# A change to a kernel

A Trainium2 kernel in Tile. Each change is traced through the code before it is run; then its result is given, and at the end why.

## The inputs

From the reference program:

~~~python
D_MODEL = 1024
BATCH = 1
SEQ = 256
DEPTH = 2
CHUNK = 64
D_FF = 4096
LN_EPS = 1e-5
NORM_EPS = 1e-6
H_A = 4
DK_A = 128
DV_A = 128
CONV_K = 4
A_QK = H_A * DK_A
A_V = H_A * DV_A
H_B = 4
D_B = 128
B_PREV = 8
REL_CLIP = 128
B_W = H_B * D_B
H_C = 8
HKV_C = 2
G_C = H_C // HKV_C
D_C = 64
WINDOW = 128
C_PREV = WINDOW // CHUNK
C_Q = H_C * D_C
C_KV = HKV_C * D_C
N_BRANCH = 3
IN_SPLITS = (A_QK, A_QK, A_V, H_A, H_A, A_V, B_W, B_W, B_W, C_Q, C_KV, C_KV)
D_IN = sum(IN_SPLITS)
kernel_name = 'hybrid_chunk_streaming_block'
_drawn_inputs = setup_inputs
def setup_inputs(seed: int = 0) -> dict:
    key = jax.random.key(seed)
    keys = list(jax.random.split(key, 32))
    f32 = jnp.float32
    L, D = DEPTH, D_MODEL
    sub_scale = (8.0 * DEPTH) ** -0.25
    def nrm(shape, scale):
        return jax.random.normal(keys.pop(), shape, f32) * scale
    def gain(shape):
        return 1.0 + nrm(shape, 0.02)
    x = nrm((BATCH, SEQ, D), 1.0)
    ln1_g = gain((L, D))
    ln1_b = nrm((L, D), 0.02)
    w_ff1_in = nrm((L, D, 2 * D_FF), D ** -0.5)
    w_ff1_out = nrm((L, D_FF, D), D_FF ** -0.5 * sub_scale)
    w_in = nrm((L, D, D_IN), D ** -0.5)
    b_in = nrm((L, D_IN), 0.02)
    conv_w = nrm((L, CONV_K, 2 * A_QK + A_V), CONV_K ** -0.5)
    a_log = jnp.log(jax.random.uniform(keys.pop(), (L, H_A), f32, 1.0, 16.0))
    dt = jnp.exp(jax.random.uniform(keys.pop(), (L, H_A), f32, math.log(1e-3), math.log(1e-1)))
    dt_bias = dt + jnp.log(-jnp.expm1(-dt))
    gdn_norm_g = gain((L, DV_A))
    rel_bias = nrm((L, H_B, CHUNK + REL_CLIP), 0.1)
    sinks = nrm((L, H_C), 0.5)
    w_gate = nrm((L, D, N_BRANCH * D), D ** -0.5)
    b_gate = nrm((L, N_BRANCH * D), 0.02)
    w_br_a = nrm((L, A_V, D), A_V ** -0.5 * sub_scale)
    w_br_b = nrm((L, B_W, D), B_W ** -0.5 * sub_scale)
    w_br_c = nrm((L, C_Q, D), C_Q ** -0.5 * sub_scale)
    w_out = nrm((L, D, D), D ** -0.5 * sub_scale)
    ln2_g = gain((L, D))
    ln2_b = nrm((L, D), 0.02)
    w_ff2_in = nrm((L, D, 2 * D_FF), D ** -0.5)
    w_ff2_out = nrm((L, D_FF, D), D_FF ** -0.5 * sub_scale)
    ln3_g = gain((L, D))
    ln3_b = nrm((L, D), 0.02)
    return {'x': x, 'ln1_g': ln1_g, 'ln1_b': ln1_b, 'w_ff1_in': w_ff1_in, 'w_ff1_out': w_ff1_out,
            'w_in': w_in, 'b_in': b_in, 'conv_w': conv_w, 'a_log': a_log, 'dt_bias': dt_bias,
            'gdn_norm_g': gdn_norm_g, 'rel_bias': rel_bias, 'sinks': sinks, 'w_gate': w_gate,
            'b_gate': b_gate, 'w_br_a': w_br_a, 'w_br_b': w_br_b, 'w_br_c': w_br_c, 'w_out': w_out,
            'ln2_g': ln2_g, 'ln2_b': ln2_b, 'w_ff2_in': w_ff2_in, 'w_ff2_out': w_ff2_out,
            'ln3_g': ln3_g, 'ln3_b': ln3_b}
def setup_inputs(seed=0):
    import zlib
    import numpy as np
    out = dict(_drawn_inputs(seed))
    spreads = {}
    factors = {'b_in': 8.0,
     'a_log': 3.836,
     'gdn_norm_g': 41.926,
     'rel_bias': 8.0,
     'sinks': 35.649,
     'b_gate': 8.0,
     'w_br_b': 2.682}
    for name, (base, spread) in spreads.items():
        noise = np.random.default_rng([zlib.crc32(name.encode()), seed]).standard_normal(out[name].shape)
        drawn = base * np.exp(spread * noise) if base else spread * noise
        out[name] = jnp.asarray(drawn.astype(out[name].dtype))
    for name, factor in factors.items():
        out[name] = (out[name] * factor).astype(out[name].dtype)
    return out
~~~

## The kernel

This version passes the check below.

~~~python
import numpy as np
import concourse.bacc as _bacc
import concourse.bass as bass
import concourse.tile as tile
from concourse import mybir
from concourse.bass_utils import run_bass_kernel_spmd
F32 = mybir.dt.float32
F32R = mybir.dt.float32r
AF = mybir.ActivationFunctionType
ALU = mybir.AluOpType
AX = mybir.AxisListType
L = 2
D = 1024
S = 256
DFF = 4096
CH = 64
ALPHA = (2.0 * L) ** 0.25
NG1 = 648
NG2 = 29
NG2P = 14
C_ID, C_SU, C_ON, C_INC, C_STR, C_LV, C_ABS, C_EYE = 0, 128, 256, 512, 576, 640, 768, 1152
NCONST = 1408
P_B2, P_BG, P_CW, P_NG = 0, 29, 53, 101
NPAR = 102
R_AL, R_DT, R_SK, R_B1 = 0, 4, 8, 16
NROW = 16 + NG1
def _constants():
    c = np.zeros((128, NCONST), np.float32)
    p = np.arange(128)
    same = (p[:, None] // CH) == (p[None, :] // CH)
    c[:, C_ID:C_ID + 128] = np.eye(128)
    c[:, C_SU:C_SU + 128] = same & (p[:, None] > p[None, :])
    c[0:64, C_ON:C_ON + 128] = 1.0
    c[64:128, C_ON + 128:C_ON + 256] = 1.0
    i = np.arange(CH)
    c[:, C_INC:C_INC + 64] = i[None, :] >= (p[:, None] % CH)
    c[:, C_STR:C_STR + 64] = i[None, :] > (p[:, None] % CH)
    for n, s in enumerate((16, 32)):
        r, q = p[:, None] % CH, i[None, :]
        m = (r // (2 * s) == q // (2 * s)) & ((r // s) % 2 == 0) & ((q // s) % 2 == 1)
        c[:, C_LV + 64 * n:C_LV + 64 * n + 64] = m
    k0 = np.arange(128)
    k1 = np.arange(256)
    for col, q, k in ((0, p, k0), (128, p + 128, k1)):
        dc = q[:, None] // CH - k[None, :] // CH
        d = np.abs(q[:, None] - k[None, :]).astype(np.float32)
        c[:, C_ABS + col:C_ABS + col + len(k)] = np.where((dc >= 0) & (dc <= 2), d, 1e30)
    c[:, C_EYE:C_EYE + 256] = np.eye(16).reshape(1, 256)
    return c
def _g2_columns():
    r = np.arange(128)
    t = []
    for h in range(4):
        t += [512 + 128 * h + r, 128 * h + r]
    t += [1024 + 128 * h + r for h in range(4)]
    t += [1544 + 128 * h + r for h in range(4)]
    for h in range(4):
        t += [2056 + 128 * h + r, 2568 + 128 * h + r]
    t += [4104 + r]
    for g in range(4):
        t += [3592 + ((r // 64) * 4 + g) * 64 + r % 64]
    return np.concatenate(t)
def _g1_columns():
    return np.concatenate([np.arange(1536, 1544), np.arange(4232, 4360), np.arange(3080, 3592)])
class Ring:
    def __init__(self, nc, pool):
        self.nc = nc
        self.pool = pool
    def tile(self, n=2048):
        return self.pool.tile([128, n], F32, tag="raw", name="raw")
    def half(self, raw, w, tags=("hi", "lo")):
        nc = self.nc
        hi = self.pool.tile([128, w], F32R, tag=tags[0], name="hi")
        lo = self.pool.tile([128, w], F32R, tag=tags[1], name="lo")
        nc.scalar.activation(out=hi, in_=raw, func=AF.Copy)
        nc.vector.tensor_tensor(out=lo, in0=raw, in1=hi.bitcast(F32), op=ALU.subtract)
        return hi, lo
    def chunk(self, src, n=2048, w=1024, tags=None):
        raw = self.tile(n)
        self.last = self.nc.sync.dma_start(out=raw, in_=src)
        return [self.half(raw[:, j * w:j * w + w], w, tags[j] if tags else ("hi", "lo")) for j in range(n // w)]
RING = ("hi", "lo")
EXTRA = (("kd", "vn"), ("oa", "vz"))
OTHER = (("ob0", "ob1"), ("oc0", "oc1"))
NLAST = 6
NFIRST = 3
TAIL = 3
class Build:
    def __init__(self, nc, tc, pool, psum, dram, a):
        self.nc, self.tc, self.pool, self.psum, self.a = nc, tc, pool, psum, a
        self.ring = Ring(nc, pool)
        self.con = pool.tile([128, NCONST], F32, name="con")
        self.nh = pool.tile([128, 16], F32, name="nh")
        nc.vector.memset(self.nh, -0.5)
        self.en = pool.tile([128, 8], F32, name="en")
        nc.vector.memset(self.en, float(np.e))
        self.dram = [dram.tile([128, 512], F32, tag=f"d{i}", name=f"d{i}") for i in range(3)]
        self.ident = self.con[:, C_ID:C_ID + 128]
        self.xh = pool.tile([128, 8, S], F32R, name="xh")
        self.xl = pool.tile([128, 8, S], F32R, name="xl")
        self.xs = [[x[:, k] for k in range(8)] for x in (self.xh, self.xl)]
        self.x = pool.tile([128, 2, D], F32, name="x")
    def tl(self, shape, tag, dt=F32):
        return self.pool.tile(shape, dt, tag=tag, name=tag)
    def ps(self, shape, tag):
        return self.psum.tile(shape, F32, tag=tag, name=tag)
    def split(self, hi, lo, src, scale=1.0):
        nc = self.nc
        nc.scalar.activation(out=hi, in_=src, func=AF.Copy, scale=scale)
        if scale == 1.0:
            nc.vector.tensor_tensor(out=lo, in0=src, in1=hi.bitcast(F32), op=ALU.subtract)
        else:
            nc.vector.scalar_tensor_tensor(out=lo, in0=src, scalar=scale, in1=hi.bitcast(F32), op0=ALU.mult, op1=ALU.subtract)
    def first(self, wi):
        nc = self.nc
        nc.scalar.activation(out=self.tl([128, 16], "pq"), in_=self.nh, func=AF.Silu)
        x0 = self.tl([128, 8, S], "kq")
        raw = [self.ring.tile() for j in range(2)]
        for k in range(8):
            j, c = k // 4, slice(k % 4 * 512, k % 4 * 512 + 512)
            nc.sync.dma_start(out=x0[:, k], in_=self.a["xT"][:, k])
            nc.sync.dma_start(out=raw[j][:, c], in_=wi[j][:, c])
        ps = [self.ps([128, S], "acc") for n in range(4)]
        hl = None
        for k in range(8):
            self.split(self.xh[:, k], self.xl[:, k], x0[:, k])
            if k % 2 == 0:
                hl = [self.tl([128, 2, 4, 128], n, F32R) for n in RING]
            c = slice(k % 4 * 512, k % 4 * 512 + 512)
            self.split(hl[0][:, k % 2], hl[1][:, k % 2], raw[k // 4][:, c].rearrange("p (n c) -> p n c", n=4))
            for n in range(4):
                self.mm3(ps[n], hl[0][:, k % 2, n], hl[1][:, k % 2, n], self.xh[:, k], self.xl[:, k], k == 0, k == 7)
        return ps
    def second(self):
        nc = self.nc
        nc.sync.dma_start(out=self.con, in_=self.a["con"])
        for t in range(2):
            nc.sync.dma_start(out=self.x[:, t], in_=self.a["x"][t * 128:(t + 1) * 128, :])
        self.residual()
    def third(self):
        nc = self.nc
        z = self.tl([128, 512], "sq")
        nc.vector.memset(z, 0.0)
        for i in (1, 2):
            nc.sync.dma_start(out=self.dram[i], in_=z)
    def residual(self):
        for t in range(2):
            self.nc.gpsimd.tensor_scalar(out=self.x[:, t], in0=self.x[:, t], scalar1=ALPHA, scalar2=None, op0=ALU.mult)
    def mm3(self, out, wh, wl, xh, xl, start, stop):
        mm = self.nc.tensor.matmul
        mm(out, wh, xh, start=start, stop=False)
        mm(out, wh, xl, start=False, stop=False)
        mm(out, wl, xh, start=False, stop=stop)
    def wide(self, out, w, xh, xl, nk):
        n = 0
        for hi, lo in w:
            for o in range(0, hi.shape[1], 128):
                ct, k = divmod(n, nk)
                self.mm3(out[:, ct], hi[:, o:o + 128], lo[:, o:o + 128], xh[k], xl[k], k == 0, k == nk - 1)
                n += 1
    def rows(self, acc, t, g, w, start, stop, hs=(0, 1)):
        mm = self.nc.tensor.matmul
        c = slice(t * 128, t * 128 + 128)
        n = acc[0].shape[1]
        for i, (x, y) in enumerate(((g[0], w[0]), (g[0], w[1]), (g[1], w[0]))):
            for h in hs:
                mm(acc[h], x[:, c], y[:, h * n:h * n + n], start=start and i == 0, stop=stop and i == 2)
    def finish(self, acc, gs, ws, scale, gb, last, start=False):
        n = len(ws)
        for t in range(2):
            for i in range(n - TAIL):
                self.rows(acc[t], t, gs[i], ws[i], start and i == 0, False)
            for h in range(2):
                for i in range(n - TAIL, n):
                    self.rows(acc[t], t, gs[i], ws[i], False, i == n - 1, (h,))
            self.norm(t, acc[t], scale, gb, last)
        if not last:
            self.residual()
    def ffn(self, wi, wo, lnp, first, last):
        nc = self.nc
        if not first:
            lng = self.load_ln(lnp)
        acc = None
        g = []
        def gate(gg, gate, up):
            s = self.tl(list(gg.shape), "cv")
            nc.scalar.activation(out=s, in_=gate, func=AF.Silu)
            nc.vector.tensor_tensor(out=gg, in0=s, in1=up, op=ALU.mult)
        n0 = 2 if first else NFIRST
        if first:
            ps = self.first(wi)
            for u in range(2):
                gg = self.tl([128, S], "th")
                gate(gg, ps[2 * u], ps[2 * u + 1])
                t = self.tl([128, 2, S], "g", F32R)
                self.split(t[:, 0], t[:, 1], gg)
                g.append((t[:, 0], t[:, 1]))
        else:
            tags = (OTHER + (RING,) * 4)[:2 * n0]
            ws, ps = [], []
            for u in range(n0):
                ws.append(self.ring.chunk(wi[u], tags=tags[2 * u:2 * u + 2]))
                ps.append(self.ps([128, 2, S], "acc" if u < 2 else "mm"))
                g.append(self.tl([128, 2, S], "g", F32R))
            for t in range(2):
                c = slice(t * 128, t * 128 + 128)
                for u in range(n0):
                    for k in range(8):
                        hi, lo = [w[:, (k % 4) * S:(k % 4) * S + S] for w in ws[u][k // 4]]
                        self.mm3r(ps[u][:, t], self.xs[0][k][:, c], self.xs[1][k][:, c], hi, lo, k == 0, k == 7)
                    gg = self.tl([128, 128], "th")
                    gate(gg, ps[u][:, t, 0:128], ps[u][:, t, 128:256])
                    tp = self.ps([128, 128], "sm")
                    nc.tensor.transpose(tp, gg, self.ident)
                    self.split(g[u][:, 0, c], g[u][:, 1, c], tp)
            g = [(t[:, 0], t[:, 1]) for t in g]
        for u in range(n0, 32):
            w = self.ring.chunk(wi[u])
            if first and u in (6, 8, 10):
                with self.tc.issue_after(self.ring.last.ins):
                    if u == 6:
                        self.second()
                    elif u == 8:
                        self.third()
                    else:
                        lng = self.load_ln(lnp, nc.sync)
            ps = self.ps([128, 2, S], "mm")
            self.wide(ps, w, self.xs[0], self.xs[1], 8)
            gg = self.tl([128, S], "th")
            gate(gg, ps[:, 0], ps[:, 1])
            t = self.tl([128, 2, S], "g", F32R)
            self.split(t[:, 0], t[:, 1], gg)
            g.append((t[:, 0], t[:, 1]))
            j = u // 2 - 1
            if u % 2 == 1 and u >= 3 and 2 * j < 32 - NLAST:
                if acc is None:
                    acc = [[self.ps([128, 512], "acc") for h in range(2)] for t in range(2)]
                for i, w in enumerate(self.ring.chunk(wo[j])):
                    for t in range(2):
                        self.rows(acc[t], t, g[2 * j + i], w, j == 0 and i == 0, False)
        tags = (EXTRA + (RING,) * 4)[:NLAST]
        ws = []
        for n in range(NLAST // 2):
            ws += self.ring.chunk(wo[16 - NLAST // 2 + n], tags=tags[2 * n:2 * n + 2])
        self.finish(acc, g[32 - NLAST:], ws, 0.5, lng, last)
    def mm3r(self, out, xh, xl, wh, wl, start, stop):
        mm = self.nc.tensor.matmul
        mm(out, xh, wh, start=start, stop=False)
        mm(out, xh, wl, start=False, stop=False)
        mm(out, xl, wh, start=False, stop=stop)
    def load_ln(self, lnp, q=None):
        gb = self.tl([128, 2, D], "kq")
        for i in range(2):
            (q or self.nc.gpsimd).dma_start(out=gb[:, i], in_=lnp[i].partition_broadcast(128))
        return gb
    def norm(self, t, acc, scale, gb, last):
        nc = self.nc
        y = self.x[:, t]
        st = self.tl([128, 2, 6], "st")
        hs = [slice(h * 512, h * 512 + 512) for h in range(2)]
        for h, c in enumerate(hs):
            nc.vector.scalar_tensor_tensor(out=y[:, c], in0=acc[h], scalar=scale, in1=y[:, c], op0=ALU.mult, op1=ALU.add)
            nc.vector.bn_stats(out=st[:, h], in_=y[:, c])
        mv = self.tl([128, 2], "mv")
        nc.vector.bn_aggr(out=mv, in_=st)
        ve = self.tl([128, 1], "ve")
        nc.vector.tensor_scalar(out=ve, in0=mv[:, 1:2], scalar1=1e-5, scalar2=None, op0=ALU.add)
        rs = self.tl([128, 1], "rs")
        nc.gpsimd.tensor_tensor(out=rs, in0=ve, in1=self.nh[:, 0:1], op=ALU.pow)
        for h, c in enumerate(hs):
            nc.vector.scalar_tensor_tensor(out=y[:, c], in0=y[:, c], scalar=mv[:, 0:1], in1=gb[:, 0, c], op0=ALU.subtract, op1=ALU.mult)
        for h, c in enumerate(hs):
            nc.vector.scalar_tensor_tensor(out=y[:, c], in0=y[:, c], scalar=rs, in1=gb[:, 1, c], op0=ALU.mult, op1=ALU.add)
            if last:
                nc.sync.dma_start(out=self.a["out"][t * 128:(t + 1) * 128, c], in_=y[:, c])
                continue
            tp = self.ps([128, 4, 128], "sm")
            for k in range(4):
                nc.tensor.transpose(tp[:, k], y[:, h * 512 + k * 128:h * 512 + k * 128 + 128], self.ident)
            k = slice(4 * h, 4 * h + 4)
            q = slice(t * 128, t * 128 + 128)
            self.split(self.xh[:, k, q], self.xl[:, k, q], tp)
    def pow(self, out, in_, n):
        self.nc.gpsimd.tensor_tensor(out=out, in0=in_, in1=self.nh[:, 0:n], op=ALU.pow)
    def diagonal(self, d, i):
        return bass.AP(d.tensor, d.offset + (i // 4) * 64 * 512 + (i % 4) * (16 * 512 + 16), [[64, 8], [512, 16], [1, 16]])
    def exp8(self, out, in_):
        self.nc.gpsimd.tensor_tensor(out=out, in0=self.en.rearrange("p (t h) -> p t h", t=2), in1=in_, op=ALU.pow)
    def mixer(self, l):
        nc, a = self.nc, self.a
        V, A, G, T = nc.vector, nc.scalar, nc.gpsimd, nc.tensor
        tl, ps, ring, con = self.tl, self.ps, self.ring, self.con
        xh, xl = self.xh, self.xl
        par = tl([128, NPAR], "par")
        q0 = nc.sync if l == 0 else G
        q0.dma_start(out=par, in_=a["par"][l])
        row = tl([128, NROW], "row")
        q0.dma_start(out=row, in_=a["row"][l].partition_broadcast(128))
        hbg = tl([128, 24], "hbg")
        V.tensor_scalar(out=hbg, in0=par[:, P_BG:P_BG + 24], scalar1=0.5, scalar2=None, op0=ALU.mult)
        b2 = par[:, P_B2:P_B2 + NG2]
        pg = [[ps([128, 324], "acc") for h in range(2)] for t in range(2)]
        ws = []
        tags = OTHER + (RING,) * 6
        for j in range(4):
            ws += ring.chunk(a["wg1"][l, j], 2 * NG1, NG1, tags[2 * j:2 * j + 2])
        for t, k in [(0, k) for k in range(7)] + [(1, 0), (0, 7)] + [(1, k) for k in range(1, 8)]:
            self.rows(pg[t], t, (xh[:, k], xl[:, k]), ws[k], k == 0, k == 7)
        g1 = tl([128, 2, NG1], "g1")
        for t in range(2):
            for h in range(2):
                w = slice(h * 324, h * 324 + 324)
                V.tensor_tensor(out=g1[:, t, w], in0=pg[t][h], in1=row[:, R_B1 + h * 324:R_B1 + h * 324 + 324], op=ALU.add)
        vb = g1[:, :, 136:648]
        vc = g1[:, :, 8:136]
        be = tl([128, 2, 4], "be")
        V.tensor_scalar(out=be, in0=g1[:, :, 0:4], scalar1=-1.0, scalar2=None, op0=ALU.mult)
        self.exp8(be, be)
        V.tensor_scalar(out=be, in0=be, scalar1=1.0, scalar2=None, op0=ALU.add)
        V.reciprocal(out=be, in_=be)
        xx = tl([128, 2, 4], "xx")
        V.tensor_tensor(out=xx, in0=g1[:, :, 4:8], in1=row[:, R_DT:R_DT + 4].unsqueeze(1).to_broadcast([128, 2, 4]), op=ALU.add)
        ee = tl([128, 2, 4], "ee")
        V.scalar_tensor_tensor(out=ee, in0=xx, scalar=-1.0, in1=xx, op0=ALU.mult, op1=ALU.min)
        self.exp8(ee, ee)
        sd = tl([128, 2, 4], "sd")
        V.tensor_scalar(out=sd, in0=ee, scalar1=2.0, scalar2=None, op0=ALU.add)
        V.reciprocal(out=sd, in_=sd)
        sv = tl([128, 2, 4], "sv")
        V.tensor_tensor(out=sv, in0=ee, in1=sd, op=ALU.mult)
        s2 = tl([128, 2, 4], "s2")
        V.tensor_tensor(out=s2, in0=sv, in1=sv, op=ALU.mult)
        lp = tl([128, 2, 4], "lp")
        V.tensor_scalar(out=lp, in0=s2, scalar1=1.0 / 15, scalar2=None, op0=ALU.mult)
        for n in (13, 11, 9, 7, 5, 3):
            V.scalar_tensor_tensor(out=lp, in0=lp, scalar=1.0 / n, in1=s2, op0=ALU.add, op1=ALU.mult)
        V.scalar_tensor_tensor(out=lp, in0=lp, scalar=1.0, in1=sv, op0=ALU.add, op1=ALU.mult)
        V.tensor_scalar(out=xx, in0=xx, scalar1=0.0, scalar2=None, op0=ALU.max)
        V.scalar_tensor_tensor(out=xx, in0=lp, scalar=2.0, in1=xx, op0=ALU.mult, op1=ALU.add)
        ea = tl([128, 4], "ea")
        G.tensor_tensor(out=ea, in0=self.en[:, 0:4], in1=row[:, R_AL:R_AL + 4], op=ALU.pow)
        gt = tl([128, 2, 4], "gt")
        V.scalar_tensor_tensor(out=gt, in0=xx, scalar=-1.0, in1=ea.unsqueeze(1).to_broadcast([128, 2, 4]), op0=ALU.mult, op1=ALU.mult)
        g8 = gt.rearrange("p t h -> p (t h)")
        def m64(c0):
            return con[:, c0:c0 + 64].unsqueeze(1).to_broadcast([128, 8, 64])
        gm = tl([128, 8, 64], "gm")
        V.tensor_tensor(out=gm, in0=g8.unsqueeze(2).to_broadcast([128, 8, 64]), in1=m64(C_INC), op=ALU.mult)
        pd = ps([128, 8, 64], "acc")
        T.matmul(pd, con[:, C_SU:C_SU + 128], gm, start=True, stop=True)
        de = tl([128, 8, 64], "dec")
        A.activation(out=de, in_=pd, func=AF.Exp)
        di = tl([128, 8, 64], "dec")
        V.tensor_tensor(out=di, in0=de, in1=m64(C_INC), op=ALU.mult)
        V.tensor_tensor(out=de, in0=de, in1=m64(C_STR), op=ALU.mult)
        psx = ps([128, 8], "acc")
        T.matmul(psx, con[:, C_SU:C_SU + 128], g8, start=True, stop=True)
        sfx = tl([128, 8], "sfx")
        A.activation(out=sfx, in_=psx, func=AF.Exp)
        eg = []
        egl = tl([128, 4, 4], "egl")
        for cc in range(2):
            pe = ps([128, 8, 64], "acc")
            T.matmul(pe, con[:, C_ON + 128 * cc:C_ON + 128 * cc + 128], gm, start=True, stop=True)
            e = tl([128, 2, 4, 64], "eg")
            A.activation(out=e, in_=pe.rearrange("p (t h) i -> p t h i", t=2), func=AF.Exp)
            eg.append(e)
            V.tensor_copy(out=egl.rearrange("p (t c) h -> p t c h", c=2)[:, :, cc], in_=e[:, :, :, 63])
        def proj(j):
            w = ring.chunk(a["wg2"][l, j])
            pj = ps([128, 2, S], "mm")
            self.wide(pj, w, self.xs[0], self.xs[1], 8)
            return pj
        def conv(pj, j, outs):
            for i in range(2):
                cin = tl([128, 3 + S], "cin")
                G.memset(cin[:, 0:3], 0.0)
                A.activation(out=cin[:, 3:], in_=pj[:, i], func=AF.Identity, bias=b2[:, 2 * j + i:2 * j + i + 1])
                cv = tl([128, S], "cv")
                w = par[:, P_CW + 4 * (2 * j + i):P_CW + 4 * (2 * j + i) + 4]
                A.activation(out=cv, in_=cin[:, 3:3 + S], func=AF.Copy, scale=w[:, 3:4])
                for q in (2, 1, 0):
                    V.scalar_tensor_tensor(out=cv, in0=cin[:, q:q + S], scalar=w[:, q:q + 1], in1=cv, op0=ALU.mult, op1=ALU.add)
                th = tl([128, S], "th")
                A.activation(out=th, in_=cv, func=AF.Tanh, scale=0.5)
                outs[i](th, cv)
        def put_kq(h, s):
            def put(th, cv):
                v = [x.rearrange("p (t c i) -> p t c i", t=2, c=2) for x in (th, cv)]
                for cc in range(2):
                    V.scalar_tensor_tensor(out=kq[:, h, :, cc, s ^ cc], in0=v[0][:, :, cc], scalar=1.0, in1=v[1][:, :, cc], op0=ALU.add, op1=ALU.mult)
            return put
        def put_v(vt, h):
            def put(th, cv):
                V.scalar_tensor_tensor(out=vt[:, h], in0=th, scalar=1.0, in1=cv, op0=ALU.add, op1=ALU.mult)
            return put
        def silu2(j):
            pj = proj(j)
            z2 = self.z2
            for i in range(2):
                zz = tl([128, S], "cv")
                A.activation(out=zz, in_=pj[:, i], func=AF.Identity, bias=b2[:, 2 * j + i:2 * j + i + 1])
                th = tl([128, S], "th")
                A.activation(out=th, in_=zz, func=AF.Tanh, scale=0.5)
                V.scalar_tensor_tensor(out=z2[:, 2 * (j - 6) + i], in0=th, scalar=1.0, in1=zz, op0=ALU.add, op1=ALU.mult)
        tt = (slice(0, 128), slice(128, 384))
        def softmax(s, sink):
            nm = tl([128, 2], "nm")
            sm = tl([128, 2], "sum")
            rs = tl([128, 2], "rsum")
            for t in range(2):
                V.tensor_reduce(out=nm[:, t:t + 1], in_=s[:, tt[t]], axis=AX.X, op=ALU.max, negate=True)
            if sink is not None:
                V.tensor_scalar(out=nm, in0=nm, scalar1=sink[1], scalar2=None, op0=ALU.min)
            for t in range(2):
                A.activation(out=s[:, tt[t]], in_=s[:, tt[t]], func=AF.Exp, bias=nm[:, t:t + 1], accum_out=sm[:, t:t + 1])
            if sink is not None:
                es = tl([128, 2], "es")
                A.activation(out=es, in_=nm, func=AF.Exp, bias=sink[0])
                V.tensor_tensor(out=sm, in0=sm, in1=es, op=ALU.add)
            V.reciprocal(out=rs, in_=sm)
            for t in range(2):
                V.tensor_scalar(out=s[:, tt[t]], in0=s[:, tt[t]], scalar1=rs[:, t:t + 1], scalar2=None, op0=ALU.mult)
            pt = ps([128, 3, 128], "sm")
            for i in range(3):
                T.transpose(pt[:, i], s[:, i * 128:i * 128 + 128], self.ident)
            pT = tl([128, 3, 128], "pT")
            A.activation(out=pT, in_=pt, func=AF.Copy)
            return pT.rearrange("p c i -> p (c i)")
        def scores(q, k):
            sc = ps([128, 384], "sm")
            T.matmul(sc[:, 0:128], q[:, 0:128], k[:, 0:128], start=True, stop=True)
            T.matmul(sc[:, 128:384], q[:, 128:256], k, start=True, stop=True)
            return sc
        def values(po, v, pT):
            T.matmul(po, v(0), pT[:, 0:256], start=True, stop=False, skip_group_check=True)
            T.matmul(po[:, 128:256], v(1), pT[:, 256:384], start=False, stop=True, skip_group_check=True)
        def keep(outs, n, po):
            if n % 2 == 0:
                outs.append(tl([128, 2, 2, S], outs[0] + str(n // 2), F32R))
            o = outs[-1][:, n % 2]
            self.split(o[:, 0], o[:, 1], po)
        def kept(outs):
            return [(o[:, i, 0], o[:, i, 1]) for o in outs[1:] for i in range(2)]
        obb, oc = ["ob"], ["oc"]
        def head_b(h):
            pj = proj(8 + h)
            qk = tl([128, 2, S], "qk")
            for i in range(2):
                A.activation(out=qk[:, i], in_=pj[:, i], func=AF.Identity, bias=b2[:, 16 + 2 * h + i:17 + 2 * h + i])
            s = tl([128, 384], "s")
            (q0 if h == 0 else G).dma_start(out=s, in_=a["rb"][l, h])
            sc = scores(qk[:, 0], qk[:, 1])
            V.scalar_tensor_tensor(out=s, in0=sc, scalar=128.0 ** -0.5, in1=s, op0=ALU.mult, op1=ALU.add)
            G.memset(s[0:64, 64:128], -1e30)
            G.memset(s[0:64, 320:384], -1e30)
            pT = softmax(s, None)
            po = ps([128, S], "sm")
            values(po, lambda t: vb[:, t, h * 128:h * 128 + 128], pT)
            keep(obb, h, po)
        kc = tl([128, S], "kc")
        nsk = tl([128, 8], "nsk")
        V.tensor_scalar(out=nsk, in0=row[:, R_SK:R_SK + 8], scalar1=-1.0, scalar2=None, op0=ALU.mult)
        def group_c(g, qc):
            pTs = []
            for kv in range(2):
                hd = kv * 4 + g
                r = slice(kv * 64, kv * 64 + 64)
                sc = scores(qc[r], kc[r])
                s = tl([128, 384], "s")
                V.scalar_tensor_tensor(out=s, in0=con[:, C_ABS:C_ABS + 384], scalar=-(2.0 ** -(hd + 1)), in1=sc, op0=ALU.mult, op1=ALU.add)
                pTs.append(softmax(s, (row[:, R_SK + hd:R_SK + hd + 1], nsk[:, hd:hd + 1])))
            po = ps([128, S], "sm")
            for j in range(2):
                for kv in range(2):
                    r = slice(kv * 64, kv * 64 + 64)
                    T.matmul(po[r, 128 * j:], vc[:, j, r], pTs[kv][:, 256 * j:256 + 128 * j], start=j == 0, stop=j == 1, skip_group_check=True)
            keep(oc, g, po)
        def proj_c(j):
            pj = proj(j) if j < 14 else None
            if j == 14:
                w = ring.chunk(a["wg2l"][l], 1024)
                pj = ps([128, 2, S], "mm")
                self.wide(pj, w, self.xs[0], self.xs[1], 8)
            qk = tl([128, 2, S], "qk")
            for i in range(1 if j == 14 else 2):
                n = 2 * j + i
                if n == 24:
                    A.activation(out=kc, in_=pj[:, 0], func=AF.Identity, bias=b2[:, 24:25])
                else:
                    V.tensor_scalar(out=qk[:, i], in0=pj[:, i], scalar1=b2[:, n:n + 1], scalar2=0.125, op0=ALU.add, op1=ALU.mult)
                    group_c(n - 25, qk[:, i])
        tg = {}
        def gates(b, j):
            w = ring.chunk(a["wgt"][l, b, j])
            pj = ps([128, 2, S], "mm")
            self.wide(pj, w, self.xs[0], self.xs[1], 8)
            t = tl([128, 2, S], "g")
            for q in range(2):
                ct = 8 * b + 2 * j + q
                A.activation(out=t[:, q], in_=pj[:, q], func=AF.Tanh, scale=0.5, bias=hbg[:, ct:ct + 1])
            tg[b, j] = t
        def branch(b, o):
            for j in range(2):
                for i, w in enumerate(ring.chunk(a["wbr"][l, b, j])):
                    pj = ps([128, 2, S], "mm")
                    self.wide(pj, [w], [x[0] for x in o], [x[1] for x in o], 4)
                    t = tg[b, 2 * j + i]
                    V.scalar_tensor_tensor(out=t, in0=t, scalar=1.0, in1=pj, op0=ALU.add, op1=ALU.mult)
                    if b != 1:
                        m = tg[1, 2 * j + i]
                        V.tensor_tensor(out=m, in0=m, in1=t, op=ALU.add)
        kq = tl([128, 4, 2, 2, 2, 64], "kq")
        pq = tl([128, 16], "pq")
        conv(proj(0), 0, [put_kq(0, 0), put_kq(0, 1)])
        gates(1, 0)
        head_b(0)
        conv(proj(1), 1, [put_kq(1, 0), put_kq(1, 1)])
        gates(1, 1)
        proj_c(12)
        conv(proj(2), 2, [put_kq(2, 0), put_kq(2, 1)])
        gates(1, 2)
        head_b(1)
        conv(proj(3), 3, [put_kq(3, 0), put_kq(3, 1)])
        gates(1, 3)
        kd = tl([128, 2, 4, 128], "kd")
        jk = tl([128, 128], "th")
        for c in range(4):
            t, cc = c // 2, c % 2
            r = slice(cc * 64, cc * 64 + 64)
            tp = ps([128, 4, 128], "acc")
            for h in range(4):
                T.transpose(tp[:, h], kq[:, h, t, cc].rearrange("p s i -> p (s i)"), self.ident)
            for h in range(4):
                A.activation(out=jk, in_=tp[:, h], func=AF.Square, accum_out=pq[:, c * 4 + h:c * 4 + h + 1])
            V.tensor_tensor(out=kd[r, t], in0=tp[r], in1=sfx[r, 4 * t:4 * t + 4].unsqueeze(2).to_broadcast([64, 4, 128]), op=ALU.mult)
        t16 = tl([128, 2, 2, 4], "t16")
        pqv = pq.rearrange("p (t c h) -> p t c h", t=2, c=2)
        for rr in range(2):
            r = slice(rr * 64, rr * 64 + 64)
            for s in range(2):
                V.tensor_scalar(out=t16[r, s], in0=pqv[r, :, rr ^ s], scalar1=4e-6, scalar2=None, op0=ALU.add)
        t16 = t16.rearrange("p s t h -> p (s t h)")
        r16 = tl([128, 16], "r16")
        self.pow(r16, t16, 16)
        be8 = be.rearrange("p t h -> p (t h)")
        cf = tl([128, 8], "cf")
        V.tensor_tensor(out=cf, in0=be8, in1=r16[:, 0:8], op=ALU.mult)
        V.tensor_tensor(out=cf, in0=cf, in1=r16[:, 0:8], op=ALU.mult)
        vs = tl([128, 8], "vs")
        V.scalar_tensor_tensor(out=vs, in0=t16[:, 0:8], scalar=0.5, in1=r16[:, 0:8], op0=ALU.mult, op1=ALU.mult)
        rq = tl([128, 8], "rq")
        V.tensor_scalar(out=rq, in0=r16[:, 8:16], scalar1=128.0 ** -0.5, scalar2=None, op0=ALU.mult)
        dc = de
        V.tensor_tensor(out=dc, in0=de, in1=cf.unsqueeze(2).to_broadcast([128, 8, 64]), op=ALU.mult)
        nn = tl([128, 8, 64], "nn")
        for t in range(2):
            pgr = ps([128, 4, 2, 64], "acc")
            for h in range(4):
                for cc in range(2):
                    T.matmul(pgr[cc * 64:cc * 64 + 64, h], kq[:, h, t, cc, cc], kq[:, h, t, cc], start=True, stop=True)
            m = slice(4 * t, 4 * t + 4)
            for cc in range(2):
                r = slice(cc * 64, cc * 64 + 64)
                V.tensor_tensor(out=di[r, m], in0=pgr[r, :, 1 - cc], in1=di[r, m], op=ALU.mult)
                V.tensor_tensor(out=nn[r, m], in0=pgr[r, :, cc], in1=dc[r, m], op=ALU.mult)
        for cc in range(2):
            for s in range(2):
                kv = kq[:, :, :, cc, s]
                G.tensor_tensor(out=kv, in0=kv, in1=eg[cc].rearrange("p t h i -> p h t i"), op=ALU.mult)
        vt = tl([128, 4, S], "vz")
        conv(proj(4), 4, [put_v(vt, 0), put_v(vt, 1)])
        gates(2, 0)
        conv(proj(5), 5, [put_v(vt, 2), put_v(vt, 3)])
        gates(2, 1)
        vn = tl([128, 2, 4, 128], "vn")
        for t in range(2):
            tp = ps([128, 4, 128], "acc")
            for h in range(4):
                T.transpose(tp[:, h], vt[:, h, t * 128:t * 128 + 128], self.ident)
            V.tensor_tensor(out=vn[:, t], in0=tp, in1=vs[:, 4 * t:4 * t + 4].unsqueeze(2).to_broadcast([128, 4, 128]), op=ALU.mult)
        def lv(n):
            o = tl([128, 8, 64], "lev")
            G.tensor_tensor(out=o, in0=nn, in1=m64(C_LV + 64 * n), op=ALU.mult)
            return o
        def blocks(lhsT, rhs):
            p = ps([128, 8, 64], "acc")
            for m in range(8):
                for cc in range(2):
                    r = slice(cc * 64, cc * 64 + 64)
                    T.matmul(p[r, m], lhsT[r, m], rhs[r, m], start=True, stop=True)
            return p
        d = self.dram
        G.dma_start(out=d[0], in_=nn.rearrange("p m i -> p (m i)"))
        nb = tl([64, 16, 16], "nb")
        qs = (nc.sync, G)
        for i in range(8):
            qs[i % 2].dma_start(out=nb[i * 8:i * 8 + 8], in_=self.diagonal(d[0], i))
        xb = tl([64, 16, 16], "xb")
        A.activation(out=xb.rearrange("p r c -> p (r c)"), in_=con[0:64, C_EYE:C_EYE + 256], func=AF.Copy)
        for k in range(15, 0, -1):
            w = 16 - k
            tb = tl([64, 16, 16], "tb")
            V.tensor_tensor(out=tb[:, 0:k, 0:w], in0=nb[:, 0:k, k:k + 1].to_broadcast([64, k, w]), in1=xb[:, k:k + 1, k:16].to_broadcast([64, k, w]), op=ALU.mult)
            V.tensor_tensor(out=xb[:, 0:k, k:16], in0=xb[:, 0:k, k:16], in1=tb[:, 0:k, 0:w], op=ALU.subtract)
        xt = tl([64, 16, 16], "nb")
        V.tensor_copy(out=xt, in_=xb.rearrange("p r c -> p c r"))
        inv = []
        for x, y in ((xb, d[1]), (xt, d[2])):
            for i in range(8):
                qs[i % 2].dma_start(out=self.diagonal(y, i), in_=x[i * 8:i * 8 + 8])
            u = tl([128, 8, 64], "sq")
            G.dma_start(out=u.rearrange("p m i -> p (m i)"), in_=y)
            inv.append(u)
        uc, tc_ = inv
        for n in range(2):
            p2 = blocks(lv(n), tc_)
            pc = tl([128, 8, 64], "eg")
            A.activation(out=pc, in_=p2, func=AF.Copy)
            pu = blocks(pc, uc)
            if n == 0:
                pt = blocks(uc, pc)
                V.tensor_tensor(out=tc_, in0=tc_, in1=pt, op=ALU.subtract)
            V.tensor_tensor(out=uc, in0=uc, in1=pu, op=ALU.subtract)
        ob = tl([128, 2, 4, 128], "oa")
        st = tl([128, 4, 128], "eg")
        for c in range(4):
            t, cc = c // 2, c % 2
            kr = slice(cc * 64, cc * 64 + 64)
            qr = slice(64 - cc * 64, 128 - cc * 64)
            for gr in range(2):
                hs = slice(2 * gr, 2 * gr + 2)
                ms = slice(4 * t + 2 * gr, 4 * t + 2 * gr + 2)
                po = ps([128, 2, 128], "acc")
                if c > 0:
                    for i in range(2):
                        h = 2 * gr + i
                        T.matmul(po[:, i], kq[:, h, t, cc], st[:, h], start=i == 0, stop=False, skip_group_check=True)
                    V.tensor_tensor(out=vn[kr, t, hs], in0=vn[kr, t, hs], in1=po[kr], op=ALU.subtract)
                pz = ps([128, 2, 128], "acc")
                for i in range(2):
                    T.matmul(pz[kr, i], uc[kr, 4 * t + 2 * gr + i], vn[kr, t, 2 * gr + i], start=True, stop=True)
                vv = tl([128, 2, 128], "vv")
                V.tensor_tensor(out=vv[kr], in0=pz[kr], in1=cf[kr, ms].unsqueeze(2).to_broadcast([64, 2, 128]), op=ALU.mult)
                if c < 3:
                    pS = ps([128, 2, 128], "acc")
                    for i in range(2):
                        T.matmul(pS[:, i], kd[kr, t, 2 * gr + i], vv[kr, i], start=True, stop=True)
                    if c == 0:
                        V.tensor_copy(out=st[:, hs], in_=pS)
                    else:
                        V.tensor_tensor(out=st[:, hs], in0=st[:, hs], in1=egl[:, c, hs].unsqueeze(2).to_broadcast([128, 2, 128]), op=ALU.mult)
                        V.tensor_tensor(out=st[:, hs], in0=st[:, hs], in1=pS, op=ALU.add)
                for i in range(2):
                    T.matmul(po[qr, i], di[kr, 4 * t + 2 * gr + i], vv[kr, i], start=c == 0, stop=True, skip_group_check=True)
                V.tensor_tensor(out=ob[qr, t, hs], in0=po[qr], in1=rq[qr, ms].unsqueeze(2).to_broadcast([64, 2, 128]), op=ALU.mult)
        z2 = self.z2 = tl([128, 4, S], "vz")
        proj_c(13)
        gates(2, 2)
        head_b(2)
        gates(2, 3)
        proj_c(14)
        gates(0, 0)
        head_b(3)
        gates(0, 1)
        silu2(6)
        gates(0, 2)
        silu2(7)
        gates(0, 3)
        hng = tl([128, 1], "hng")
        V.tensor_scalar(out=hng, in0=par[:, P_NG:P_NG + 1], scalar1=0.5, scalar2=None, op0=ALU.mult)
        oa = tl([128, 2, 4, S], "kq", F32R)
        ss = tl([128, 8], "ss")
        for t in range(2):
            jk = tl([128, 128], "th")
            for h in range(4):
                A.activation(out=jk, in_=ob[:, t, h], func=AF.Square, accum_out=ss[:, 4 * t + h:4 * t + h + 1])
            m = slice(4 * t, 4 * t + 4)
            V.tensor_scalar(out=ss[:, m], in0=ss[:, m], scalar1=1.0 / 128, scalar2=1e-6, op0=ALU.mult, op1=ALU.add)
            rr = tl([128, 4], "rr")
            self.pow(rr, ss[:, m], 4)
            V.tensor_tensor(out=ob[:, t], in0=ob[:, t], in1=rr.unsqueeze(2).to_broadcast([128, 4, 128]), op=ALU.mult)
            tp = ps([128, 4, 2, 64], "acc")
            for h in range(4):
                T.transpose(tp[:, h].rearrange("p c i -> p (c i)"), ob[:, t, h], self.ident)
            og = tl([128, 4, 128], "gm")
            for cc in range(2):
                V.scalar_tensor_tensor(out=og[:, :, cc * 64:cc * 64 + 64], in0=tp[:, :, 1 - cc], scalar=hng,
                                       in1=z2[:, :, t * 128 + cc * 64:t * 128 + cc * 64 + 64], op0=ALU.mult, op1=ALU.mult)
            c = slice(t * 128, t * 128 + 128)
            self.split(oa[:, 0, :, c], oa[:, 1, :, c], og)
        branch(1, kept(obb))
        branch(2, kept(oc))
        branch(0, [(oa[:, 0, h], oa[:, 1, h]) for h in range(4)])
        mh = []
        for j in range(4):
            for q in range(2):
                m = tl([128, 2, S], "g", F32R)
                self.split(m[:, 0], m[:, 1], tg[1, j][:, q], 0.5)
                mh.append((m[:, 0], m[:, 1]))
        gb = self.load_ln(a["ln"][l, 1])
        acc = [[ps([128, 512], "acc") for h in range(2)] for t in range(2)]
        ws = []
        tags = (RING,) * (8 - NLAST) + EXTRA + (RING,) * 4
        for j in range(4):
            ws += ring.chunk(a["wout"][l, j], tags=tags[2 * j:2 * j + 2])
        for k in range(8 - NLAST):
            for t in range(2):
                self.rows(acc[t], t, mh[k], ws[k], k == 0, False)
        self.finish(acc, mh[8 - NLAST:], ws[8 - NLAST:], 1.0, gb, False)
BUFS = dict(raw=3, hi=5, lo=5, g=12, dec=2, eg=2, cin=2, cv=2, th=2, sq=2, s=2, pT=2, qk=2, vv=2, lev=1,
            st=2, mv=2, ve=2, rs=2, nm=4, sum=4, rsum=4, es=4)
class Pool:
    def __init__(self, pool, bufs):
        self.pool, self.bufs = pool, bufs
    def tile(self, shape, dt, tag=None, name=None):
        tag = tag or name
        return self.pool.tile(shape, dt, tag=tag, name=name, bufs=self.bufs.get(tag, 1))
def emit(tc, nc, a):
    with tc.tile_pool(name="sb", bufs=1) as sb, tc.tile_pool(name="ps", bufs=1, space=bass.MemoryType.PSUM) as pp, \
            tc.tile_pool(name="dr", bufs=1, space=bass.MemoryType.DRAM) as dr:
        b = Build(nc, tc, Pool(sb, BUFS), Pool(pp, dict(acc=4, mm=2, sm=2)), dr, a)
        for l in range(L):
            b.ffn(a["w1i"][l], a["w1o"][l], a["ln"][l, 0], l == 0, False)
            b.mixer(l)
            b.ffn(a["w2i"][l], a["w2o"][l], a["ln"][l, 2], False, l == L - 1)
def _layout(v):
    f = {k: np.asarray(x, dtype=None) for k, x in v.items()}
    c = np.ascontiguousarray
    o = {}
    o["con"] = _constants()
    x = f["x"].reshape(S, D)
    o["x"] = c(x)
    o["xT"] = c(x.reshape(S, 8, 128).transpose(2, 1, 0))
    for n in (1, 2):
        w = f[f"w_ff{n}_in"].reshape(L, 8, 128, 2, 32, 128)
        wi = c(w.transpose(0, 4, 2, 3, 1, 5)).reshape(L, 32, 128, 2048)
        wf = c(w.transpose(0, 4, 2, 1, 3, 5)).reshape(L, 32, 128, 2048)
        for l in range(L):
            if n == 2 or l > 0:
                wi[l, :NFIRST] = wf[l, :NFIRST]
            else:
                wi[0, :2] = wf[0, :2].reshape(2, 128, 2, 4, 256).transpose(2, 1, 3, 0, 4).reshape(2, 128, 2048)
        o[f"w{n}i"] = wi
        w = f[f"w_ff{n}_out"].reshape(L, 16, 2, 128, D)
        o[f"w{n}o"] = c(w.transpose(0, 1, 3, 2, 4)).reshape(L, 16, 128, 2048)
    c2, c1 = _g2_columns(), _g1_columns()
    w = f["w_in"][:, :, c2].reshape(L, 8, 128, NG2, 128).transpose(0, 3, 2, 1, 4)
    o["wg2"] = c(w[:, :28].reshape(L, NG2P, 2, 128, 1024).transpose(0, 1, 3, 2, 4)).reshape(L, NG2P, 128, 2048)
    o["wg2l"] = c(w[:, 28]).reshape(L, 128, 1024)
    w = f["w_in"][:, :, c1].reshape(L, 4, 2, 128, NG1)
    o["wg1"] = c(w.transpose(0, 1, 3, 2, 4)).reshape(L, 4, 128, 2 * NG1)
    w = f["w_gate"].reshape(L, 8, 128, 3, 4, 2, 128)
    o["wgt"] = c(w.transpose(0, 3, 4, 2, 5, 1, 6)).reshape(L, 3, 4, 128, 2048)
    wc = f["w_br_c"].reshape(L, 2, 4, 64, D).transpose(0, 2, 1, 3, 4).reshape(L, 512, D)
    w = np.stack([f["w_br_a"], f["w_br_b"], wc], 1).reshape(L, 3, 4, 128, 2, 4, 128)
    o["wbr"] = c(w.transpose(0, 1, 4, 3, 5, 2, 6)).reshape(L, 3, 2, 128, 2048)
    w = f["w_out"].reshape(L, 4, 2, 128, D)
    o["wout"] = c(w.transpose(0, 1, 3, 2, 4)).reshape(L, 4, 128, 2048)
    par = np.concatenate([
        f["b_in"][:, c2].reshape(L, NG2, 128).transpose(0, 2, 1),
        f["b_gate"].reshape(L, 24, 128).transpose(0, 2, 1),
        f["conv_w"][:, :, np.concatenate([c2[:1024], c2[1024:1536]])].reshape(L, 4, 12, 128).transpose(0, 3, 2, 1).reshape(L, 128, 48),
        f["gdn_norm_g"].reshape(L, 128, 1)], 2)
    o["par"] = c(par)
    o["row"] = c(np.concatenate([f["a_log"], f["dt_bias"], f["sinks"], f["b_in"][:, c1]], 1))
    p = np.arange(128)
    idx = np.concatenate([np.clip(p[:, None] - np.arange(128)[None, :], -63, 128) + 63,
                          np.clip(p[:, None] + 128 - np.arange(256)[None, :], -63, 128) + 63], 1)
    o["rb"] = c(f["rel_bias"][:, :, idx])
    o["ln"] = c(np.stack([np.stack([f[f"ln{n}_g"], f[f"ln{n}_b"]], 1) for n in (1, 2, 3)], 1))
    return o
def kernel(**inputs):
    arrays = _layout(inputs)
    nc = _bacc.Bacc("TRN2", target_bir_lowering=False, num_devices=1)
    a = {k: nc.dram_tensor(k, v.shape, F32, kind="ExternalInput").ap() for k, v in arrays.items()}
    a["out"] = nc.dram_tensor("out", (S, D), F32, kind="ExternalOutput").ap()
    with tile.TileContext(nc, schedule_with_timeline_sim=True) as tc:
        emit(tc, nc, a)
    r = run_bass_kernel_spmd(nc, [arrays], core_ids=[0])
    return r.results[0]["out"].reshape(1, S, D)
~~~

## The check

Each version is built for the chip and then run in the instruction-level simulator with its race detector on. The run must end, and the outputs must be finite and agree with the reference within bounds. A version can fail by a data race, a semaphore race, a deadlock, NaN or inf, wrong values, a read of memory that it has not written, or a refusal by the build. The simulator fills memory that was never written with NaN and refuses most reads of bytes that still belong to an earlier tile. Tile gives a tile its slot at its first write; tiles of one tag take their slots in the order in which the code first writes them, while other ready work may be reordered; a deadlock over slots is found when the kernel is built. The race detector takes semaphore waits and drains, with what follows from them, as order. Queue order serves between TensorE's matmuls and transposes, except in the row-tile case below; on another engine it does not order a compute instruction's write after an earlier compute instruction's read, whatever the distance. It also counts as data races, when nothing orders them, two engines on one PSUM bank and 32-partition quadrant, reads included; two matmuls from different row tiles of one tiling mode into one bank and quadrant; and two Pool instructions in which different Q7 cores both read or both write the same 16 partitions, the cores being counted from each operand's start partition. A wait on an engine's compute instruction covers its earlier compute instructions. Most reads of SBUF or PSUM bytes last written under another tensor's name are refused, padding included.

## Change 1, to the kernel above

~~~diff
--- before.py
+++ after.py
@@ -82,7 +82,7 @@
 RING = ("hi", "lo")
 EXTRA = (("kd", "vn"), ("oa", "vz"))
 OTHER = (("ob0", "ob1"), ("oc0", "oc1"))
-NLAST = 6
+NLAST = 8
 NFIRST = 3
 TAIL = 3
 class Build:
~~~

### Trace

1. The diff has one hunk: `NLAST = 6` becomes 8. Its readers are: the ffn interleave test `2 * j < 32 - NLAST`; the ffn tail tags, `wo` indices and `g[32 - NLAST:]`; and in the mixer, the tags `(RING,) * (8 - NLAST) + EXTRA + (RING,) * 4`, the loop `for k in range(8 - NLAST)` and the slices `mh[8 - NLAST:]`, `ws[8 - NLAST:]`. Pool tags touched are raw, hi, lo, kd, vn, oa, vz, g and PSUM acc.

2. FFN coverage. The interleave runs for odd u from 3 with 2j < 24, so j = 0 at u = 3, j = 5 at u = 13, and j = 11 last at u = 25. It covers `wo[0..11]` and g 0 to 23. The tail loads `wo[16 - 4 + n]` for n = 0..3, that is 12 to 15, paired with g 24 to 31. Nothing is missed or taken twice.

3. FFN tags. `(EXTRA + (RING,) * 4)[:NLAST]` has only 6 entries. For n = 3, `tags[6:8]` is the empty tuple; is that an index error? `tags[j] if tags else ("hi", "lo")` takes the default, so the last two pieces are RING. The tail thus has two EXTRA pairs and six RING pairs.

4. Six RING pairs meet `hi=5, lo=5`. ws[2] to ws[6] hold the slots and ws[7] needs ws[2] released. In code order, `finish` uses ws[7] for t = 0 before t = 1 touches ws[2]. Is that a cycle? The t = 1 rows for i = 0, 1, 2 write acc[1], which does not depend on acc[0] or on ws[7], so they are ready work and may go ahead of t = 0's last rows. After them ws[2] is free. No dependence leads back to ws[7], so no deadlock is forced.

5. The g ring has 12 slots. After u = 25 the tail holds g 24 to 31, 8 tiles. In the middle of the run u needs g[u-3] onward, a few tiles. It fits.

6. FFN accumulation start. `self.rows(acc[t], t, g[2 * j + i], w, j == 0 and i == 0, False)` still starts each acc bank at j = 0. `finish` continues with start False, which is correct there.

7. Mixer output projection, tags. `(RING,) * 0 + EXTRA + (RING,) * 4` gives 6 entries, with j = 3 falling to RING as in step 3. ws[0], ws[1] land in kd/vn and oa/vz; kd, vn, ob and z2 have had their last reads by the time the oa product exists, and slot release orders the new writes. The six-over-five ring again resolves through t = 1 rows.

8. Mixer start flag. `for k in range(8 - NLAST):` is now `range(0)`, with no trips. That loop held the only `k == 0` start for these four acc tiles. With 6 it ran k = 0, 1 and started both t and both h.

9. Next is `self.finish(acc, mh[8 - NLAST:], ws[8 - NLAST:], 1.0, gb, False)`, now with slices from 0. The signature is `start=False`, and the call passes six positional arguments, the last False being `last`. So `start and i == 0` is False for i = 0, and the h loop passes False outright. No matmul into acc[t][h] has start set: the first product for t = 0, h = 0 is `mm(acc[h], ..., start=False, stop=False)` into a freshly allocated tile.

10. What lies in those banks? The acc tag has 4 slots, used earlier by `pd`, `pe`, `po`, `pz`, `pS` and last by the `tp` of the oa transposes. Those are fp32 matmuls and transposes, which set the written-bits of their columns. As the Trainium skill's PSUM page puts it, a matmul without the first flag adds where the bit is set and overwrites where it is clear. So the first product adds onto leftovers under other tile names. For instance, each `tp` fills 512 columns of its bank on all 128 partitions.

11. Is there a memset or a zeroing write of acc in between? `acc = [[ps([128, 512], "acc") for h in range(2)] for t in range(2)]` is followed only by weight loads, then `finish`. Nothing closes it. Every schedule meets it in layer 0's mixer.

12. Ranking. The ffn parts hold. The certain fault is accumulation into unstarted PSUM tiles: the adding matmul reads bytes that belong to an earlier tile, and the check refuses such reads. Were the add let through, the values would be stale sums and the result wrong; a group check is a lesser possibility. Forecast: the run stops on the read of another tile's PSUM data.

Verdict before the run: it reads memory that it has not written, or goes out of bounds (chance of passing: 3 in 100).

### Result

The version read memory that it had not written, or went out of bounds.

~~~text
RuntimeError: Attempt to read data for psum tensor acc_6037 (id: 159) accessed memory that's potentially conflicting with
  - acc_4586 (line 718, 
~~~

## Trying a fix

Steps 8 to 10 and 12 found it: the refused PSUM tensor `acc_6037` (id: 159) fits the mixer's unstarted product, and `acc_4586` (line 718, where the message is cut) likely an earlier user of its slot. Passing `start=NLAST == 8` lets `finish` start each bank exactly when the earlier loop is empty.

~~~diff
--- before.py
+++ after.py
@@ -708,5 +708,5 @@
             for t in range(2):
                 self.rows(acc[t], t, mh[k], ws[k], k == 0, False)
-        self.finish(acc, mh[8 - NLAST:], ws[8 - NLAST:], 1.0, gb, False)
+        self.finish(acc, mh[8 - NLAST:], ws[8 - NLAST:], 1.0, gb, False, start=NLAST == 8)
 BUFS = dict(raw=3, hi=5, lo=5, g=12, dec=2, eg=2, cin=2, cv=2, th=2, sq=2, s=2, pT=2, qk=2, vv=2, lev=1,
             st=2, mv=2, ve=2, rs=2, nm=4, sum=4, rsum=4, es=4)
~~~

`finish` has 8 products and `TAIL` 3, so its first loop reaches i = 0 and starts all four banks once; each start overwrites the full 512 columns. The six `RING` pairs over five slots remain, but the failing version already got through the build with the same slot demands. The feed-forward calls keep their starts at j = 0. A fault hidden behind the first stop is the small remaining risk. Chance of passing: 93 in 100.

The patched version passed the check.

The run confirms that the build and the simulator accept eight products in the closing call once it carries the start; on a chip the patched version was not run. It is a cure: `start=NLAST == 8` lets the i = 0 rows start all four banks, adds no wait, and gives up neither overlap nor any part of the change. The feed-forward call needs no such argument, since its interleaved loop starts the banks at j = 0.

## Why change 1 failed

The first matmul into each bank and quadrant of a fresh PSUM tile must carry the start flag, unless the tile has been zeroed first and no matmul of the group carries the flag; otherwise it adds to what the slot's earlier tile left wherever the written-bit is set. Before the change, trips k = 0 and 1 of the mixer's loop protected the later `finish`: the k = 0 rows started both halves for both t.

A chip would be harmed. The Trainium skill's PSUM page says that a matmul without the first flag adds where the written-bit is set. The four new tiles fill all four acc slots, among them at least the one that held the second 512-column fp32 tile `tp`, where at least the columns of its last transpose have their bits set. The failing version was not run on a chip.

The trace in hindsight. Steps 8 and 9 decided it and hold; step 11 rightly found no zeroing write in between. Recounted: j runs 0 to 11 up to u = 25, leaving `wo` 12 to 15 and g 24 to 31; 2 EXTRA plus 6 RING pairs meet 5 ring slots. The doubt of step 4 is settled: the failing version stopped on a data read, not a slot cycle, and the patched version passed with the same ring demand. Of the outcomes weighed in step 12, the stale read came about and the group check did not. The passing run shows no second fault behind the first.

To carry over. When a constant splits an accumulation between an opening loop and a closing call, check at the new value that the first matmul into each fresh PSUM tile still carries the start flag, above all when the opening loop may run zero times.
